# A change to a kernel

A Trainium2 kernel in Tile for eight cores. Each change is traced through the code before it is run; then its result is given, and at the end why.

## The reference

~~~python
import math
import jax
import jax.numpy as jnp
from jax import lax
import numpy as np
D_MODEL = 1024
BATCH = 1
SEQ = 2048
DEPTH = 1
GDN_HEADS = 8
GDN_HEAD_DIM = 128
GDN_WIDTH = GDN_HEADS * GDN_HEAD_DIM
GDN_CONV = 4
CHUNK = 64
CONV_WIDTH = 1024
SHORT_CONV = 3
MIX_WIDTH = GDN_WIDTH + CONV_WIDTH
EPS = 1e-6
PROJ_SPLITS = (
    3 * GDN_WIDTH,
    GDN_WIDTH,
    GDN_HEADS,
    GDN_HEADS,
    CONV_WIDTH,
    CONV_WIDTH,
    CONV_WIDTH,
    CONV_WIDTH,
)
PROJ_WIDTH = sum(PROJ_SPLITS)
kernel_name = "hybrid_gdn_shortconv_block"
def rmsnorm(x, w):
    xf = x.astype(jnp.float32)
    xf = xf * lax.rsqrt(jnp.mean(xf * xf, axis=-1, keepdims=True) + EPS)
    return (xf * w.astype(jnp.float32)).astype(x.dtype)
def l2norm(x):
    return x * lax.rsqrt(jnp.sum(x * x, axis=-1, keepdims=True) + EPS)
def causal_depthwise_conv(x, w):
    K = w.shape[0]
    L = x.shape[1]
    xp = jnp.pad(x, ((0, 0), (K - 1, 0), (0, 0)))
    return sum(xp[:, j:j + L] * w[j] for j in range(K))
def gated_delta_rule_chunked(q, k, v, g, beta):
    Bsz, L, H, DK = q.shape
    DV = v.shape[-1]
    n = L // CHUNK
    def chunks(t):
        return t.reshape(Bsz, n, CHUNK, H, -1).transpose(0, 3, 1, 2, 4)
    q, k, v = chunks(q), chunks(k), chunks(v)
    g = g.reshape(Bsz, n, CHUNK, H).transpose(0, 3, 1, 2)
    beta = beta.reshape(Bsz, n, CHUNK, H).transpose(0, 3, 1, 2)
    g = jnp.cumsum(g, axis=-1)
    causal = jnp.tril(jnp.ones((CHUNK, CHUNK), dtype=bool))
    strict = jnp.tril(jnp.ones((CHUNK, CHUNK), dtype=bool), k=-1)
    decay = jnp.exp(jnp.where(causal, g[..., :, None] - g[..., None, :], -jnp.inf))
    k_beta = k * beta[..., None]
    v_beta = v * beta[..., None]
    A = jnp.where(strict, jnp.einsum('bhnid,bhnjd->bhnij', k_beta, k) * decay, 0.0)
    eye = jnp.eye(CHUNK, dtype=q.dtype)
    rhs = jnp.concatenate([v_beta, k_beta * jnp.exp(g)[..., None]], axis=-1)
    sol = lax.linalg.triangular_solve(eye + A, rhs, left_side=True, lower=True,
                                      unit_diagonal=True)
    u = sol[..., :DV]
    w = sol[..., DV:]
    attn_intra = jnp.where(causal, jnp.einsum('bhnid,bhnjd->bhnij', q, k) * decay, 0.0)
    g_last = g[..., -1]
    k_state = k * jnp.exp(g_last[..., None] - g)[..., None]
    q_decay = q * jnp.exp(g)[..., None]
    def step(S, inp):
        qd, w_c, u_c, a_c, ks, gl = inp
        v_new = u_c - jnp.einsum('bhck,bhkv->bhcv', w_c, S)
        o = jnp.einsum('bhck,bhkv->bhcv', qd, S) + jnp.einsum('bhij,bhjv->bhiv', a_c, v_new)
        S = S * jnp.exp(gl)[..., None, None] + jnp.einsum('bhck,bhcv->bhkv', ks, v_new)
        return S, o
    xs = tuple(jnp.moveaxis(t, 2, 0) for t in (q_decay, w, u, attn_intra, k_state, g_last))
    S0 = jnp.zeros((Bsz, H, DK, DV), dtype=q.dtype)
    _, o = lax.scan(step, S0, xs)
    return o.transpose(1, 0, 3, 2, 4).reshape(Bsz, L, H, DV)
def hybrid_layer(x, norm_in_w, w_in, conv_qkv_w, A_log, dt_bias, gdn_norm_w,
                 conv_w, conv_b, w_out):
    Bsz, L, _ = x.shape
    h = rmsnorm(x, norm_in_w)
    proj = h @ w_in
    split_at = [int(i) for i in np.cumsum(PROJ_SPLITS)[:-1]]
    qkv, z_g, b_g, a_g, gate_b, gate_c, h_c, z_c = jnp.split(proj, split_at, axis=-1)
    qkv = jax.nn.silu(causal_depthwise_conv(qkv, conv_qkv_w))
    q, k, v = jnp.split(qkv, 3, axis=-1)
    shp = (Bsz, L, GDN_HEADS, GDN_HEAD_DIM)
    q = l2norm(q.reshape(shp).astype(jnp.float32)) * (GDN_HEAD_DIM ** -0.5)
    k = l2norm(k.reshape(shp).astype(jnp.float32))
    v = v.reshape(shp).astype(jnp.float32)
    beta = jax.nn.sigmoid(b_g.astype(jnp.float32))
    g = -jnp.exp(A_log.astype(jnp.float32)) * jax.nn.softplus(
        a_g.astype(jnp.float32) + dt_bias.astype(jnp.float32))
    o = gated_delta_rule_chunked(q, k, v, g, beta).astype(x.dtype)
    o = rmsnorm(o, gdn_norm_w) * jax.nn.silu(z_g.reshape(shp))
    o = o.reshape(Bsz, L, GDN_WIDTH)
    y_c = gate_b * (causal_depthwise_conv(gate_c * h_c, conv_w) + conv_b)
    y_c = y_c * jax.nn.silu(z_c)
    mix = jnp.concatenate([o, y_c], axis=-1)
    return x + mix @ w_out
def setup_float32(seed: int = 0) -> dict:
    key = jax.random.key(0)
    ks = jax.random.split(key, 12)
    f32 = jnp.float32
    x = jax.random.normal(ks[0], (BATCH, SEQ, D_MODEL), f32)
    norm_in_w = 1.0 + 0.02 * jax.random.normal(ks[1], (DEPTH, D_MODEL), f32)
    w_in = jax.random.normal(ks[2], (DEPTH, D_MODEL, PROJ_WIDTH), f32) * D_MODEL ** -0.5
    conv_qkv_w = jax.random.normal(ks[3], (DEPTH, GDN_CONV, 3 * GDN_WIDTH), f32) * GDN_CONV ** -0.5
    A_log = jnp.log(jax.random.uniform(ks[4], (DEPTH, GDN_HEADS), f32, minval=1.0, maxval=16.0))
    dt = jnp.exp(jax.random.uniform(ks[5], (DEPTH, GDN_HEADS), f32,
                                    minval=math.log(1e-3), maxval=math.log(1e-1)))
    dt_bias = dt + jnp.log(-jnp.expm1(-dt))
    gdn_norm_w = 1.0 + 0.02 * jax.random.normal(ks[6], (DEPTH, GDN_HEAD_DIM), f32)
    conv_w = jax.random.normal(ks[7], (DEPTH, SHORT_CONV, CONV_WIDTH), f32) * SHORT_CONV ** -0.5
    conv_b = 0.01 * jax.random.normal(ks[8], (DEPTH, CONV_WIDTH), f32)
    w_out = jax.random.normal(ks[9], (DEPTH, MIX_WIDTH, D_MODEL), f32) * MIX_WIDTH ** -0.5
    final_norm_w = 1.0 + 0.02 * jax.random.normal(ks[10], (D_MODEL,), f32)
    return {"x": x, "norm_in_w": norm_in_w, "w_in": w_in, "conv_qkv_w": conv_qkv_w,
            "A_log": A_log, "dt_bias": dt_bias, "gdn_norm_w": gdn_norm_w,
            "conv_w": conv_w, "conv_b": conv_b, "w_out": w_out,
            "final_norm_w": final_norm_w}
def reference_float32(x, norm_in_w, w_in, conv_qkv_w, A_log, dt_bias, gdn_norm_w,
              conv_w, conv_b, w_out, final_norm_w):
    for layer in range(DEPTH):
        x = hybrid_layer(x, norm_in_w[layer], w_in[layer], conv_qkv_w[layer],
                         A_log[layer], dt_bias[layer], gdn_norm_w[layer],
                         conv_w[layer], conv_b[layer], w_out[layer])
    return rmsnorm(x, final_norm_w)
_drawn_inputs = setup_float32
def setup_float32(seed=0):
    import zlib
    import numpy as np
    out = dict(_drawn_inputs(seed))
    spreads = {}
    factors = {'norm_in_w': 2.811, 'gdn_norm_w': 7.763, 'conv_b': 8.0, 'final_norm_w': 2.923}
    for name, (base, spread) in spreads.items():
        noise = np.random.default_rng([zlib.crc32(name.encode()), seed]).standard_normal(out[name].shape)
        drawn = base * np.exp(spread * noise) if base else spread * noise
        out[name] = jnp.asarray(drawn.astype(out[name].dtype))
    for name, factor in factors.items():
        out[name] = (out[name] * factor).astype(out[name].dtype)
    return out
def setup_inputs():
    return {k: jnp.asarray(v).astype(jnp.bfloat16) for k, v in setup_float32(0).items()}
def reference(**inputs):
    out = reference_float32(**{k: v.astype(jnp.float32) for k, v in inputs.items()})
    return jax.tree.map(lambda v: v.astype(jnp.bfloat16), out)
~~~

## The kernel

This version passes the check below. Lines that stand in the diff are not repeated here, as marked.

~~~python
from concourse import mybir
import concourse.bass as bass
BF = mybir.dt.bfloat16
F32 = mybir.dt.float32
I32 = mybir.dt.int32
AF = mybir.ActivationFunctionType
OP = mybir.AluOpType
GROUPS = [list(range(8))]
EPS = 1e-6
def input_shard_spec():
    return {}
def bc(ap, axis, n):
    u = ap.unsqueeze(axis)
    shp = list(u.shape)
    shp[axis] = n
    return u.to_broadcast(shp)
def kernel(tc, ins, outs):
    nc = tc.nc
    out = outs[0]
    x = ins["x"][0]
    w_in = ins["w_in"][0].rearrange("(k p) c -> p k c", p=128)
    w_out = ins["w_out"][0].rearrange("(k p) c -> p k c", p=128)
    cq = ins["conv_qkv_w"][0]
    cw = ins["conv_w"][0]
    pid = nc.sync.partition_id()
    from contextlib import ExitStack
    with ExitStack() as es:
        cst = es.enter_context(tc.sbuf_pool(name="cst", bufs=1))
        big = es.enter_context(tc.sbuf_pool(name="big", bufs=4))
        wk = es.enter_context(tc.sbuf_pool(name="wk", bufs=2))
        ps = es.enter_context(tc.psum_pool(name="ps", bufs=2))
        def mm(o, l, r, start=True, stop=True, **kw):
# ... lines 33 to 39 stand in the diff
        loadx(0)
        loadx(1)
        COLS = [0, 1024, 2048, 3072, 6160, 5136, 4112, 7184]
        W = [cst.tile([128, 8, 128], BF, name=f"w{i}") for i in range(8)]
        def loadw(i):
            return nc.sync.dma_start(out=W[i][:], in_=w_in[:, :, bass.ds(pid * 128 + COLS[i], 128)])
        loadw(1)
        loadw(0)
        prm = cst.tile([32, 128], BF, name="prm")
        nc.vector.memset(prm[:], 0.0)
        prn = cst.tile([32, 128], BF, name="prn")
        nc.vector.memset(prn[:], 0.0)
        nc.scalar.dma_start(out=prn[0:8, :], in_=ins["norm_in_w"][0].rearrange("(k p) -> k p", p=128))
        nc.scalar.dma_start(out=prn[8:9, :], in_=ins["gdn_norm_w"][:, :])
        wab = cst.tile([128, 8, 16], BF, name="wab")
        nc.scalar.dma_start(out=wab[:], in_=w_in[:, :, 4096:4112])
        dtb = cst.tile([128, 8], BF, name="dtb")
# ... lines 57 to 62 stand in the diff
        nc.gpsimd.iota(ii[:], [[1, 128]], base=0, channel_multiplier=0)
        xi = cst.tile([128, 128], I32, name="xi")
        nc.vector.tensor_tensor(out=xi[:], in0=ji[:], in1=ii[:], op=OP.bitwise_xor)
        pairi = cst.tile([128, 128], I32, name="pairi")
        identf = cst.tile([128, 128], F32, name="identf")
        nc.vector.tensor_tensor(out=identf[:], in0=ji[:], in1=ii[:], op=OP.is_equal)
        ident = cst.tile([128, 128], BF, name="ident")
        nc.vector.tensor_copy(out=ident[:], in_=identf[:])
        uincl = cst.tile([128, 128], F32, name="uincl")
        nc.vector.tensor_tensor(out=uincl[:], in0=ji[:], in1=ii[:], op=OP.is_le)
        lstr = cst.tile([128, 128], F32, name="lstr")
        nc.vector.tensor_tensor(out=lstr[:], in0=ji[:], in1=ii[:], op=OP.is_gt)
        uinb = cst.tile([128, 128], BF, name="uinb")
        nc.vector.tensor_copy(out=uinb[:], in_=uincl[:])
        ustr = cst.tile([128, 128], F32, name="ustr")
        nc.vector.tensor_tensor(out=ustr[:], in0=ji[:], in1=ii[:], op=OP.is_lt)
        xu = cst.tile([128, 128], F32, name="xu")
        nc.vector.tensor_tensor(out=xu[:], in0=xi[:], in1=ustr[:], op=OP.mult)
        onef = cst.tile([128, 128], F32, name="onef")
        nc.vector.memset(onef[:], 1.0)
        oneb = cst.tile([128, 1], BF, name="oneb")
# ... lines 84 to 113 stand in the diff
        mine = [cst.tile([128, 2, 8, 64], BF, name=f"mine{h}") for h in range(2)]
        ev = [big.tile([128, 8, 8, 64], BF, tag="big", name=f"ev{s}") for s in range(4)]
# ... lines 116 to 123 stand in the diff
                order(nc.gpsimd.tensor_copy(out=m, in_=m), dep)
            with tc.collective(replica_groups=GROUPS, shared_outs=[ev[s][:]], sems=1, stream=f"ag{s}") as cc:
# ... lines 126 to 159 stand in the diff
            cc.wait_inc(recv, inc, acquire=[gall[:]])
        gather(1, gi)
        order(loadw(2), mine_inst[0])
        nc.sync.dma_start(out=prm[8:20, :], in_=cq[:, :].rearrange("j (b c) -> j b c", b=3)[:, :, bass.ds(pid * 128, 128)])
        nc.sync.dma_start(out=prm[20:23, :], in_=cw[:, bass.ds(pid * 128, 128)])
        nc.sync.dma_start(out=prm[23:24, :], in_=ins["conv_b"][:, bass.ds(pid * 128, 128)])
        order(loadw(3), gi)
        for i in range(4, 8):
            loadw(i)
        def late_loads(dep):
            fnw2 = cst.tile([128, 512], BF, name="fnw2")
            xr = [cst.tile([128, 512], BF, name=f"xr{q}") for q in range(4)]
            wo = cst.tile([128, 16, 1024], BF, name="wo")
            for i in (2, 3, 0, 1):
                order(nc.sync.dma_start(out=wo[:, 4 * i:4 * i + 4, :], in_=w_out[:, 4 * i:4 * i + 4, :]), dep)
            for hf in range(2):
                pr, sl = slice(hf * 64, hf * 64 + 64), slice(hf * 512, hf * 512 + 512)
                order(nc.sync.dma_start(out=fnw2[pr, :], in_=ins["final_norm_w"][sl].unsqueeze(0).to_broadcast([64, 512])), dep)
# ... lines 178 to 190 stand in the diff
                for s in range(2):
# ... lines 192 to 226 stand in the diff
        def cqw(b, j):
            return par_t[:, 8 + j * 3 + b:9 + j * 3 + b]
# ... lines 229 to 242 stand in the diff
            for kb in range(8):
                proj_last[0] = mm(p[:], W[blk][:, kb, :], ev[sb][:, :, kb, :], start=(kb == 0), stop=(kb == 7))
                if kb % 2 == 1:
                    yield
        prevP = [None, None, None]
        prevC = [None]
        Sb_prev = [None]
        st = [dict() for _ in range(4)]
        def genA(sb):
            d = st[sb]
            kq = d["kq"] = wk.tile([128, 4, 2, 128], BF, name="kq")
            kT = d["kT"] = wk.tile([128, 4, 128], BF, name="kT")
            vT = d["vT"] = wk.tile([128, 4, 128], BF, name="vT", bufs=1)
            dst = [kq[:, :, 1, :], kT[:], vT[:]]
            for b in (1, 0, 2):
                r = []
                yield from proj(b, sb, r)
                P = wk.tile([128, 515], BF, name=f"P{b}")
                if sb == 0:
                    nc.gpsimd.memset(P[:, 0:3], 0.0)
                else:
                    nc.gpsimd.tensor_copy(out=P[:, 0:3], in_=prevP[b][:, 512:515])
                prevP[b] = P
                nc.scalar.activation(out=P[:, 3:515], in_=r[0][:], func=AF.Copy)
                t = [wk.tile([128, 512], BF, name=f"t{j}") for j in range(4)]
                for j in range(4):
                    nc.vector.tensor_scalar(out=t[j][:], in0=P[:, j:j + 512], scalar1=cqw(b, j), scalar2=None, op0=OP.mult)
                    if j % 2 == 1:
                        yield
                nc.vector.tensor_tensor(out=t[0][:], in0=t[0][:], in1=t[1][:], op=OP.add)
                nc.vector.tensor_tensor(out=t[2][:], in0=t[2][:], in1=t[3][:], op=OP.add)
                yield
                nc.vector.tensor_tensor(out=t[0][:], in0=t[0][:], in1=t[2][:], op=OP.add)
                silu(dst[b], t[0][:].rearrange("p (n t) -> p n t", n=4))
                yield
        def genZ(sb):
            r = []
            yield from proj(3, sb, r)
            sz = st[sb]["sz"] = wk.tile([128, 512], BF, name="sz")
            silu(sz[:], r[0][:])
            yield
        def par(t, l, odd):
            b = 2 ** l
            return t.rearrange("p n (m e b) -> p n m e b", e=2, b=b)[:, :, :, odd, :]
        def genB(sb):
            d = st[sb]
            kq, kT, vT = d["kq"], d["kT"], d["vT"]
            cs = slice(sb * 4, sb * 4 + 4)
            qT = kq[:, :, 1, :]
            k2 = wk.tile([128, 4, 128], BF, tag="sq", name="k2")
            q2 = wk.tile([128, 4, 128], BF, tag="sq", name="q2")
            nc.scalar.activation(out=k2[:], in_=kT[:], func=AF.Square)
            nc.gpsimd.tensor_tensor(out=q2[:], in0=qT, in1=qT, op=OP.mult)
            qd = wk.tile([128, 4, 128], BF, name="qd")
            nc.gpsimd.tensor_tensor(out=qd[:], in0=qT, in1=EGB[:, cs, :], op=OP.mult)
            yield
            pss = ps.tile([128, 8], F32, tag="g", name="pss")
            for n in range(4):
                mm(pss[:, n:n + 1], k2[:, n, :], oneb[:])
                mm(pss[:, 4 + n:5 + n], q2[:, n, :], oneb[:])
            sq = wk.tile([128, 4], F32, name="sqq")
            nc.vector.tensor_scalar(out=sq[:], in0=pss[:, 4:8], scalar1=EPS, scalar2=128.0 * 128.0 * EPS, op0=OP.add, op1=OP.mult)
            sk = wk.tile([128, 4], F32, name="sk")
            nc.vector.tensor_scalar(out=sk[:], in0=pss[:, 0:4], scalar1=EPS, scalar2=None, op0=OP.add)
            rk = wk.tile([128, 4], F32, name="rk")
            nc.gpsimd.tensor_tensor(out=rk[:], in0=sk[:], in1=nh[:, 0:4], op=OP.pow)
            vk = wk.tile([128, 4, 2, 128], BF, name="vk")
            UAK = wk.tile([128, 4, 3, 128], BF, name="UAK")
            yield
            rc = wk.tile([128, 4], F32, name="rc")
            nc.vector.reciprocal(out=rc[:], in_=sk[:])
            cn = wk.tile([128, 4], F32, name="cn")
            cnb = wk.tile([128, 4], BF, name="cnb")
            ce = wk.tile([128, 4], F32, name="ce")
            cv = wk.tile([128, 4], F32, name="cv")
            nc.vector.scalar_tensor_tensor(out=cnb[:], in0=rc[:], scalar=-1.0, in1=beta[:, cs], op0=OP.mult, op1=OP.mult)
            pcb = ps.tile([128, 4, 128], F32, tag="g", name="pcb")
            for n in range(4):
                mm(pcb[:, n, :], cnb[:, n:n + 1].to_broadcast([128, 128]), ident[:])
            nc.vector.scalar_tensor_tensor(out=cn[:], in0=rc[:], scalar=-1.0, in1=beta[:, cs], op0=OP.mult, op1=OP.mult)
            nc.vector.tensor_tensor(out=ce[:], in0=cn[:], in1=eg3[:, 0, cs], op=OP.mult)
            yield
            nc.vector.tensor_tensor(out=kq[:, :, 0, :], in0=pcb[:], in1=kT[:], op=OP.mult)
            nc.vector.tensor_tensor(out=cv[:], in0=rk[:], in1=beta[:, cs], op=OP.mult)
            yield
            for n2 in range(2):
                pkk = ps.tile([128, 2, 2, 128], F32, tag="g", name="pkk")
                for m in range(2):
                    n = n2 * 2 + m
                    mm(pkk[:, m], kT[:, n, :], kq[:, n])
                nc.vector.tensor_tensor(out=UAK[:, n2 * 2:n2 * 2 + 2, 0:2, :], in0=pkk[:], in1=bc(DT[:, sb * 4 + n2 * 2:sb * 4 + n2 * 2 + 2, :], 2, 2), op=OP.mult)
                yield
            Um = [wk.tile([128, 4, 128], BF, name=f"Um{l}", bufs=1) for l in range(7)]
            R = wk.tile([128, 4, 128], BF, name="R")
            T = wk.tile([128, 4, 128], BF, name="T")
            nc.vector.tensor_tensor(out=Um[0][:], in0=UAK[:, :, 0, :], in1=bc(msk[0][:], 1, 4), op=OP.mult)
            nc.vector.tensor_tensor(out=R[:], in0=Um[0][:], in1=bc(ident[:], 1, 4), op=OP.add)
            for l in range(1, 7):
                nc.gpsimd.tensor_tensor(out=Um[l][:], in0=UAK[:, :, 0, :], in1=bc(msk[l][:], 1, 4), op=OP.mult)
            yield
            nc.vector.transpose(out=T[:].rearrange("p a b -> p (a b)"), in_=R[:].rearrange("p a b -> p (a b)"))
            ptk = ps.tile([128, 2, 4, 128], BF, tag="g", name="ptk")
            for n in range(4):
                nc.tensor.transpose(ptk[:, 0, n, :], kT[:, n, :], ident[:])
                nc.tensor.transpose(ptk[:, 1, n, :], vT[:, n, :], ident[:])
            yield
            for n in range(4):
                nc.scalar.activation(out=UAK[:, n, 2, :], in_=ptk[:, 0, n, :], func=AF.Copy, scale=eg3[:, 1, sb * 4 + n:sb * 4 + n + 1])
                nc.scalar.activation(out=vk[:, n, 1, :], in_=ptk[:, 0, n, :], func=AF.Copy, scale=ce[:, n:n + 1])
                nc.scalar.activation(out=vk[:, n, 0, :], in_=ptk[:, 1, n, :], func=AF.Copy, scale=cv[:, n:n + 1])
                if n % 2 == 1:
                    yield
            for l in range(1, 7):
                b = 2 ** l
                nb = 64 // b
                Et = E[l - 1]
                pe_ = ps.tile([128, 4, nb, b], F32, tag="lev", bufs=1, name="pe_")
                for n in range(4):
                    mm(pe_[:, n], Um[l][:, n, :], par(T[:], l, 0)[:, n])
                idb = bc(ident[:].rearrange("p (m e b) -> p m e b", e=2, b=b)[:, :, 0, :], 1, 4)
                nc.vector.tensor_tensor(out=par(Et[:], l, 0), in0=pe_[:], in1=idb, op=OP.add)
                yield
                ptr = ps.tile([128, 2, 4, nb, b], F32, tag="levtr", bufs=1, name="ptr")
                for n in range(4):
                    if l < 6:
                        mm(ptr[:, 1, n], R[:, n, :], par(Et[:], l, 0)[:, n])
                for n in range(4):
                    mm(ptr[:, 0, n], Et[:, n, :], par(R[:], l, 1)[:, n])
                if l < 6:
                    nc.scalar.activation(out=par(T[:], l, 0).rearrange("p n m b -> p (n m) b"), in_=ptr[:, 1].rearrange("p n m b -> p (n m) b"), func=AF.Copy)
                nc.scalar.activation(out=par(R[:], l, 1).rearrange("p n m b -> p (n m) b"), in_=ptr[:, 0].rearrange("p n m b -> p (n m) b"), func=AF.Copy)
                yield
            uw = wk.tile([128, 4, 2, 128], BF, name="uw")
            for n2 in range(2):
                puw = ps.tile([128, 2, 2, 128], F32, tag="g", name="puw")
                for m in range(2):
                    n = n2 * 2 + m
                    mm(puw[:, m], R[:, n, :], vk[:, n])
                nc.scalar.activation(out=uw[:, n2 * 2:n2 * 2 + 2], in_=puw[:], func=AF.Copy)
                yield
            QP = wk.tile([128, 4, 128], BF, name="QP")
            MT = wk.tile([128, 4, 128], BF, name="MT")
            for n2 in range(2):
                pqm = ps.tile([128, 2, 2, 128], F32, tag="g", name="pqm")
                s2 = slice(n2 * 2, n2 * 2 + 2)
                for m in range(2):
                    n = n2 * 2 + m
                    mm(pqm[:, m], uw[:, n, 1, :], UAK[:, n, 1:3, :])
                nc.vector.tensor_tensor(out=QP[:, s2, :], in0=pqm[:, :, 0, :], in1=qd[:, s2, :], op=OP.add)
                nc.scalar.activation(out=MT[:, s2, :], in_=pqm[:, :, 1, :], func=AF.Copy)
                yield
            d.update(sq=sq, UAK=UAK, uw=uw, QP=QP, MT=MT)
        def genC(sb):
            d = st[sb]
            UAK, uw, QP, MT = d["UAK"], d["uw"], d["QP"], d["MT"]
            po = ps.tile([128, 4, 128], F32, tag="o", bufs=1, name="po")
            for n in range(4):
                c = sb * 4 + n
                Sb = Sb_prev[0]
                if c < 15:
                    pS = ps.tile([128, 128], F32, tag="S", bufs=1, name="pS")
                    mm(pS[:], UAK[:, n, 2, :], uw[:, n, 0, :], start=True, stop=(c == 0))
                    Sn = wk.tile([128, 128], BF, name="Sn")
                    if c == 0:
                        nc.vector.tensor_copy(out=Sn[:], in_=pS[:])
                        nc.vector.tensor_copy(out=Sf[:], in_=pS[:])
                    else:
                        mm(pS[:], MT[:, n, :], Sb[:], start=False, stop=True)
                        nc.vector.scalar_tensor_tensor(out=Sn[:], in0=Sf[:], scalar=eg3[:, 2, c:c + 1], in1=pS[:], op0=OP.mult, op1=OP.add)
                        nc.vector.scalar_tensor_tensor(out=Sf[:], in0=Sf[:], scalar=eg3[:, 2, c:c + 1], in1=pS[:], op0=OP.mult, op1=OP.add)
                    Sb_prev[0] = Sn
                mm(po[:, n, :], uw[:, n, 0, :], UAK[:, n, 1, :], start=True, stop=(c == 0))
                if c > 0:
                    mm(po[:, n, :], Sb[:], QP[:, n, :], start=False, stop=True)
                yield
            sz = d["sz"]
            o2 = wk.tile([128, 4, 128], BF, tag="sq", name="o2")
            nc.scalar.activation(out=o2[:], in_=po[:], func=AF.Square)
            oz = wk.tile([128, 512], BF, name="oz", bufs=1)
            nc.vector.scalar_tensor_tensor(out=oz[:], in0=po[:].rearrange("p a b -> p (a b)"), scalar=gnw, in1=sz[:], op0=OP.mult, op1=OP.mult)
            yield
            pso = ps.tile([128, 8], F32, tag="g", name="pso")
            for n in range(4):
                mm(pso[:, n:n + 1], o2[:, n, :], oneb[:])
            mo = wk.tile([128, 4], F32, name="mo")
            nc.vector.tensor_tensor(out=mo[:], in0=pso[:, 0:4], in1=d["sq"][:], op=OP.add)
            yield
            ro = wk.tile([128, 4], F32, name="ro")
            nc.gpsimd.tensor_tensor(out=ro[:], in0=mo[:], in1=nh[:, 0:4], op=OP.pow)
            rob = wk.tile([128, 4], BF, name="rob")
            nc.vector.tensor_scalar(out=rob[:], in0=ro[:], scalar1=float(128.0 ** 0.5), scalar2=None, op0=OP.mult)
            yield
            pro = ps.tile([128, 512], F32, tag="g", name="pro")
            for n in range(4):
                mm(pro[:, n * 128:n * 128 + 128], rob[:, n:n + 1].to_broadcast([128, 128]), ident[:])
            nc.vector.tensor_tensor(out=mixslice(mixo, sb), in0=pro[:], in1=oz[:], op=OP.mult)
            yield
            a2a(allo[sb], mixo[sb], f"ao{sb}")
        def genD(sb):
            r = []
            yield from proj(4, sb, r)
            hc = wk.tile([128, 512], BF, name="hc", bufs=1)
            nc.scalar.activation(out=hc[:], in_=r[0][:], func=AF.Copy)
            yield from proj(5, sb, r)
            C = wk.tile([128, 514], BF, name="C")
            if sb == 0:
                nc.gpsimd.memset(C[:, 0:2], 0.0)
            else:
                nc.gpsimd.tensor_copy(out=C[:, 0:2], in_=prevC[0][:, 512:514])
            prevC[0] = C
            nc.vector.tensor_tensor(out=C[:, 2:514], in0=r[1][:], in1=hc[:], op=OP.mult)
            yield
            t = [wk.tile([128, 512], BF, name=f"ct{j}", tag=f"t{j}") for j in range(3)]
            nc.vector.tensor_scalar(out=t[0][:], in0=C[:, 0:512], scalar1=cww(0), scalar2=cbb, op0=OP.mult, op1=OP.add)
            nc.vector.tensor_scalar(out=t[1][:], in0=C[:, 1:513], scalar1=cww(1), scalar2=None, op0=OP.mult)
            yield
            nc.vector.tensor_scalar(out=t[2][:], in0=C[:, 2:514], scalar1=cww(2), scalar2=None, op0=OP.mult)
            nc.vector.tensor_tensor(out=t[0][:], in0=t[0][:], in1=t[1][:], op=OP.add)
            yield
            nc.vector.tensor_tensor(out=t[0][:], in0=t[0][:], in1=t[2][:], op=OP.add)
            yield from proj(6, sb, r)
            y = wk.tile([128, 512], BF, name="y", bufs=1)
            nc.vector.tensor_tensor(out=y[:], in0=r[2][:], in1=t[0][:], op=OP.mult)
            yield from proj(7, sb, r)
            szc = wk.tile([128, 512], BF, name="szc", bufs=1)
            silu(szc[:], r[3][:])
            nc.vector.tensor_tensor(out=mixslice(mixc, sb), in0=y[:], in1=szc[:], op=OP.mult)
            yield
            a2a(allc[sb], mixc[sb], f"ac{sb}")
        def a2a(dst, src, name):
            with tc.collective(replica_groups=GROUPS, shared_outs=[dst[:]], sems=1, stream=name) as cc:
                (recv,) = cc.sems
                inc = cc.remote_dma_broadcast_einops(dst[:], src[:], remote_sem=recv, rearrange="R P S F -> S P R F")
                cc.wait_inc(recv, inc, acquire=[dst[:]])
        def send_out(og, yo, name):
            with tc.collective(replica_groups=GROUPS, shared_outs=[og[:]], sems=1, stream=name) as cc:
                (recv,) = cc.sems
                inc = cc.remote_dma_broadcast_einops(og[:], yo, remote_sem=recv, repeat="R p f -> S p R f")
                cc.wait_inc(recv, inc, acquire=[og[:]])
        def rms_scale(total_ap):
            s2 = wk.tile([128, 1], F32, name="s2")
            nc.vector.tensor_scalar(out=s2[:], in0=total_ap, scalar1=1.0 / 1024, scalar2=EPS, op0=OP.mult, op1=OP.add)
            s3 = wk.tile([128, 1], F32, name="s3")
            nc.gpsimd.tensor_tensor(out=s3[:], in0=s2[:], in1=nh[:, 0:1], op=OP.pow)
            return s3
        def genO(q):
            p = ps.tile([128, 512], F32, tag="proj", name="pout")
            for src, base in ((allc[q], 8), (allo[q], 0)):
                for r in range(8):
                    for hf in range(2):
                        mm(p[hf * 64:hf * 64 + 64, :], src[:, r, :], wo[:, base + r, hf * 512:hf * 512 + 512], start=(base == 8 and r == 0), stop=(base == 0 and r == 7))
                    if r % 2 == 1:
                        yield
            yt = wk.tile([128, 512], F32, tag="yt", name="yt2", bufs=1)
            nc.vector.tensor_tensor(out=yt[:], in0=p[:], in1=xr[q][:], op=OP.add)
            s1 = wk.tile([128, 1], F32, name="s1")
            nc.scalar.activation(out=junk[:, 0:512], in_=yt[:], func=AF.Square, accum_out=s1[:])
            yield
            pt1 = ps.tile([128, 1], F32, tag="g", name="pt1")
            mm(pt1[:], pair[:], s1[:])
            s3 = rms_scale(pt1[:])
            yield
            yo = wk.tile([128, 512], BF, tag="yo", name="yo2", bufs=1)
            nc.vector.scalar_tensor_tensor(out=yo[:], in0=yt[:], scalar=s3[:], in1=fnw2[:], op0=OP.mult, op1=OP.mult)
            og = big.tile([128, 8, 512], BF, tag="big", name=f"ogq{q}")
            send_out(og, yo[:], f"ogq{q}")
            for hf in range(2):
                nc.sync.dma_start(out=out[0, q * 512:q * 512 + 512, hf * 512:hf * 512 + 512].rearrange("(r p) d -> p r d", p=64), in_=og[hf * 64:hf * 64 + 64, :, :])
            yield
        def run(*gens):
            live = [[g, 0, n] for g, n in gens]
            while live:
                live.sort(key=lambda e: (e[1] + 0.5) / e[2])
                e = live[0]
                try:
                    next(e[0])
                    e[1] += 1
                except StopIteration:
                    live.remove(e)
        def seq(*gs):
# ... lines 523 to 532 stand in the diff
        run((genB(0), nB), (seq(genA(1), genZ(0), genD(0)), nA + nZ + nD))
        run((genB(1), nB), (genC(0), nC), (seq(genA(2), genZ(1), genD(1)), nA + nZ + nD))
        run((genB(2), nB), (genC(1), nC), (seq(genA(3), genO(0), genZ(2), genD(2)), nA + nZ + nD + nO))
        run((genB(3), nB), (genC(2), nC), (seq(genO(1), genZ(3), genD(3)), nZ + nD + nO))
        run((genC(3), nC), (genO(2), nO))
        run((genO(3), nO))
~~~

## The check

Each version is built for the chip and then run in the instruction-level simulator with its race detector on. The run must end, and the outputs must be finite and agree with the reference within bounds. A version can fail by a data race, a semaphore race, a deadlock, NaN or inf, wrong values, a read of memory that it has not written, or a refusal by the build. The simulator fills memory that was never written with NaN and refuses most reads of bytes that still belong to an earlier tile. Tile gives a tile its slot at its first write; tiles of one tag take their slots in the order in which the code first writes them, while other ready work may be reordered; a deadlock over slots is found when the kernel is built.

## Change 1, to the kernel above

~~~diff
--- before.py
+++ after.py
@@ -33,7 +33,7 @@
             return nc.tensor.matmul(o, lhsT=l, rhs=r, start=start, stop=stop, **kw)
         warm = cst.tile([128, 1], F32, name="warm")
         nc.vector.memset(warm[:], 0.0)
-        nc.scalar.activation(out=warm[:], in_=warm[:], func=AF.Softplus)
+        nc.scalar.activation(out=warm[:], in_=warm[:], func=AF.Ln, bias=1.0)
         xt = [wk.tile([128, 1024], BF, tag="yt", name="xt0", bufs=1), wk.tile([128, 1024], BF, tag="oz", name="xt1", bufs=1)]
         def loadx(h):
             nc.sync.dma_start(out=xt[h][:], in_=x.rearrange("(s q) d -> s q d", s=4)[2 * h:2 * h + 2, bass.ds(pid * 64, 64), :])
@@ -57,6 +57,11 @@
         nc.scalar.dma_start(out=dtb[:], in_=ins["dt_bias"][:, :].to_broadcast([128, 8]))
         alg = cst.tile([128, 8], BF, name="alg")
         nc.scalar.dma_start(out=alg[:], in_=ins["A_log"][:, :].to_broadcast([128, 8]))
+        def order(inst, dep, sync=True):
+            tc.add_manual_dep(inst.ins, dep.ins.name, mybir.DependencyInfo(mybir.DependencyClass.Sync if sync else mybir.DependencyClass.NoSync, mybir.DependencyReason.DATA), reason="order")
+        ET = mybir.EngineType
+        man = ExitStack()
+        man.enter_context(tc.manual_schedule(engines={ET.PE, ET.DVE, ET.Activation}))
         ji = cst.tile([128, 128], I32, name="ji")
         ii = cst.tile([128, 128], I32, name="ii")
         nc.gpsimd.iota(ji[:], [[0, 128]], base=0, channel_multiplier=1)
@@ -84,30 +89,18 @@
         nc.vector.memset(oneb[:], 1.0)
         nh = cst.tile([128, 8], F32, name="nh")
         nc.vector.memset(nh[:], -0.5)
-        epst = cst.tile([128, 1], F32, name="epst")
-        nc.vector.memset(epst[:], EPS)
         pair = cst.tile([128, 128], F32, name="pair")
         nc.vector.tensor_single_scalar(out=pairi[:], in_=xi[:], scalar=63, op=OP.bitwise_and)
         pair_inst = nc.vector.tensor_scalar(out=pair[:], in0=pairi[:], scalar1=0.0, scalar2=None, op0=OP.is_equal)
-        gl = []
-        for l in range(8):
-            t = cst.tile([128, 128], BF, name=f"gge{l}")
-            nc.vector.tensor_scalar(out=t[:], in0=xu[:], scalar1=float(2 ** l), scalar2=None, op0=OP.is_ge)
-            gl.append(t)
-        msk = []
-        for l in range(7):
-            t = cst.tile([128, 128], BF, name=f"msk{l}")
-            nc.vector.tensor_tensor(out=t[:], in0=gl[l][:], in1=gl[l + 1][:], op=OP.subtract)
-            msk.append(t)
-        E = []
-        for l in range(1, 7):
-            t = cst.tile([128, 4, 128], BF, name=f"E{l}")
-            nc.gpsimd.tensor_copy(out=t[:], in_=bc(ident[:], 1, 4))
-            E.append(t)
+        oh = cst.tile([128, 16], BF, name="oh")
+        ohi = cst.tile([128, 16], I32, name="ohi")
+        nc.vector.tensor_single_scalar(out=ohi[:], in_=xi[:, 0:16], scalar=15, op=OP.bitwise_and)
+        nc.vector.tensor_scalar(out=oh[:], in0=ohi[:], scalar1=0.0, scalar2=None, op0=OP.is_equal)
+        gv3 = cst.tile([128, 112], F32, name="gv3")
+        nc.vector.memset(gv3[:], 0.0)
         pn = ps.tile([128, 32], BF, tag="g", name="pn")
         nc.tensor.transpose(pn[:], prn[:], ident[0:32, 0:32])
         nw = cst.tile([128, 16], F32, name="nw")
-        nc.vector.tensor_copy(out=nw[:], in_=pn[:, 0:16])
         gnw = nw[:, 8:9]
         ss = cst.tile([128, 2], F32, name="ss")
         rstd = cst.tile([128, 2], F32, name="rstd")
@@ -116,8 +109,6 @@
         junk = cst.tile([128, 1024], BF, name="junk")
         pg = ps.tile([128, 2, 16], F32, tag="o", bufs=1, name="pg")
         mine_inst = []
-        def order(inst, dep, sync=True):
-            tc.add_manual_dep(inst.ins, dep.ins.name, mybir.DependencyInfo(mybir.DependencyClass.Sync if sync else mybir.DependencyClass.NoSync, mybir.DependencyReason.DATA), reason="order")
         def gather(s, dep=None):
             if dep is not None:
                 m = mine[s // 2][0:1, s % 2, 0, 0:1]
@@ -126,34 +117,55 @@
                 (recv,) = cc.sems
                 inc = cc.remote_dma_broadcast_einops(ev[s][:].rearrange("p r k t -> p r (k t)"), mine[s // 2][:, s % 2].rearrange("p k t -> p (k t)"), remote_sem=recv, repeat="R p f -> S p R f")
                 cc.wait_inc(recv, inc, acquire=[ev[s][:]])
+        pt = [None, None]
+        def square(h):
+            nc.scalar.activation(out=junk[:], in_=xt[h][:], func=AF.Square, accum_out=ss[:, h:h + 1])
+        def rms(h):
+            nc.vector.tensor_scalar(out=ss[:, h:h + 1], in0=ss[:, h:h + 1], scalar1=1.0 / 1024, scalar2=EPS, op0=OP.mult, op1=OP.add)
+            return nc.gpsimd.tensor_tensor(out=rstd[:, h:h + 1], in0=ss[:, h:h + 1], in1=nh[:, 0:1], op=OP.pow)
+        xs = [wk.tile([128, 1024], BF, tag="yo", name="xs0", bufs=1), junk]
+        def scale(h):
+            nc.vector.tensor_scalar(out=xs[h][:], in0=xt[h][:], scalar1=rstd[:, h:h + 1], scalar2=None, op0=OP.mult)
+            pt[h] = ps.tile([128, 8, 128], BF, tag="g", name=f"pt{h}")
+            for kb in range(8):
+                nc.tensor.transpose(pt[h][:, kb, :], xs[h][:, kb * 128:(kb + 1) * 128], ident[:])
+        def norm(h, s):
+            mine_inst.append(nc.vector.tensor_tensor(out=mine[h][:, s], in0=pt[h][:, :, s * 64:s * 64 + 64], in1=bc(nw[:, 0:8], 2, 64), op=OP.mult))
+        square(0)
+        square(1)
+        rms(0)
+        scale(0)
+        rsi = rms(1)
+        nc.vector.tensor_copy(out=nw[:], in_=pn[:, 0:16])
+        norm(0, 0)
+        gather(0)
+        scale(1)
+        norm(0, 1)
+        norm(1, 0)
+        norm(1, 1)
         for h in range(2):
-            nc.scalar.activation(out=junk[:], in_=xt[h][:], func=AF.Square, accum_out=ss[:, h:h + 1])
-            ssi = nc.vector.tensor_scalar(out=ss[:, h:h + 1], in0=ss[:, h:h + 1], scalar1=1.0 / 1024, scalar2=EPS, op0=OP.mult, op1=OP.add)
-            order(ssi, pair_inst, False)
-            nc.gpsimd.tensor_tensor(out=rstd[:, h:h + 1], in0=ss[:, h:h + 1], in1=nh[:, 0:1], op=OP.pow)
-            xs = wk.tile([128, 1024], BF, tag="yo", name="xs", bufs=1)
-            nc.vector.tensor_scalar(out=xs[:], in0=xt[h][:], scalar1=rstd[:, h:h + 1], scalar2=None, op0=OP.mult)
-            pt = ps.tile([128, 8, 128], BF, tag="g", name="pt")
-            for kb in range(8):
-                nc.tensor.transpose(pt[:, kb, :], xs[:, kb * 128:(kb + 1) * 128], ident[:])
-            for s in range(2):
-                mine_inst.append(nc.vector.tensor_tensor(out=mine[h][:, s], in0=pt[:, :, s * 64:s * 64 + 64], in1=bc(nw[:, 0:8], 2, 64), op=OP.mult))
-                if h == 0 and s == 0:
-                    gather(0)
             for kb in range(8):
                 for s in range(2):
                     mm(pg[s * 64:s * 64 + 64, h, :], mine[h][:, s, kb, :], wab[:, kb, :], start=(kb == 0), stop=(kb == 7))
+        E = []
+        for l in range(1, 7):
+            t = cst.tile([128, 4, 128], BF, name=f"E{l}")
+            order(nc.gpsimd.tensor_copy(out=t[:], in_=bc(ident[:], 1, 4)), rsi, False)
+            E.append(t)
         negA = cst.tile([128, 8], F32, name="negA")
-        pre = cst.tile([128, 2, 8], F32, name="pre")
+        nc.scalar.activation(out=negA[:], in_=alg[:], func=AF.Exp)
+        pre = cst.tile([128, 2, 16], F32, name="pre")
+        ab = cst.tile([128, 2, 16], F32, name="ab")
         gsend = cst.tile([128, 8, 2, 2], F32, name="gsend")
         gall = cst.tile([128, 8, 2, 2], F32, name="gall")
-        nc.vector.tensor_tensor(out=pre[:], in0=pg[:, :, 8:16], in1=bc(dtb[:], 1, 2), op=OP.add)
-        sp = nc.scalar.activation(out=pre[:], in_=pre[:], func=AF.Softplus)
-        th = cst.tile([128, 2, 8], F32, name="th")
-        order(nc.scalar.activation(out=negA[:], in_=alg[:], func=AF.Exp), sp, False)
-        nc.scalar.activation(out=th[:], in_=pg[:, :, 0:8], func=AF.Tanh, scale=0.5)
-        gi = nc.vector.scalar_tensor_tensor(out=gsend[:, :, :, 1].rearrange("p s h -> p h s"), in0=pre[:], scalar=-1.0, in1=bc(negA[:], 1, 2), op0=OP.mult, op1=OP.mult)
-        nc.vector.tensor_scalar(out=gsend[:, :, :, 0].rearrange("p s h -> p h s"), in0=th[:], scalar1=0.5, scalar2=0.5, op0=OP.mult, op1=OP.add)
+        nc.vector.tensor_scalar(out=pre[:, :, 0:8], in0=pg[:, :, 0:8], scalar1=-1.0, scalar2=None, op0=OP.mult)
+        nc.vector.tensor_tensor(out=pre[:, :, 8:16], in0=pg[:, :, 8:16], in1=bc(dtb[:], 1, 2), op=OP.add)
+        nc.vector.scalar_tensor_tensor(out=ab[:], in0=pre[:], scalar=-1.0, in1=pre[:], op0=OP.mult, op1=OP.max)
+        nc.scalar.activation(out=ab[:], in_=ab[:], func=AF.Exp, scale=-1.0)
+        nc.scalar.activation(out=ab[:], in_=ab[:], func=AF.Ln, bias=1.0)
+        nc.vector.scalar_tensor_tensor(out=pre[:], in0=pre[:], scalar=0.0, in1=ab[:], op0=OP.max, op1=OP.add)
+        nc.scalar.activation(out=gsend[:, :, :, 0].rearrange("p s h -> p h s"), in_=pre[:, :, 0:8], func=AF.Exp, scale=-1.0)
+        gi = nc.vector.scalar_tensor_tensor(out=gsend[:, :, :, 1].rearrange("p s h -> p h s"), in0=pre[:, :, 8:16], scalar=-1.0, in1=bc(negA[:], 1, 2), op0=OP.mult, op1=OP.mult)
         with tc.collective(replica_groups=GROUPS, shared_outs=[gall[:]], sems=1, stream="gate") as cc:
             (recv,) = cc.sems
             inc = cc.remote_dma_broadcast_einops(gall[:].rearrange("p r h k -> p r (h k)"), gsend[:].rearrange("p r h k -> p r (h k)"), remote_sem=recv, rearrange="R P S F -> S P R F")
@@ -178,13 +190,24 @@
                 for q in range(4):
                     order(nc.sync.dma_start(out=xr[q][pr, :], in_=x[bass.ds(pid * 64 + q * 512, 64), sl]), dep)
             return fnw2, xr, wo
+        gl = []
+        for l in range(8):
+            t = cst.tile([128, 128], BF, name=f"gge{l}")
+            nc.vector.tensor_scalar(out=t[:], in0=xu[:], scalar1=float(2 ** l), scalar2=None, op0=OP.is_ge)
+            gl.append(t)
+        msk = []
+        for l in range(7):
+            t = cst.tile([128, 128], BF, name=f"msk{l}")
+            nc.vector.tensor_tensor(out=t[:], in0=gl[l][:], in1=gl[l + 1][:], op=OP.subtract)
+            msk.append(t)
         beta = cst.tile([128, 16], F32, name="beta")
-        gv = cst.tile([128, 16], F32, name="gv")
+        gv = gv3[:, 0:16]
         DT = cst.tile([128, 16, 128], BF, name="DT")
         EGB = cst.tile([128, 16, 128], BF, name="EGB")
         eg3 = cst.tile([128, 3, 16], F32, name="eg3")
         gc = cst.tile([128, 16], F32, name="gc")
         exps = []
+        dts = []
         def genG():
             pgp = ps.tile([128, 2, 2, 4, 2], F32, tag="g", name="pgp")
             for h in range(2):
@@ -192,35 +215,55 @@
                     for e in range(2):
                         q = slice(s * 64, s * 64 + 64)
                         mm(pgp[e * 64:e * 64 + 64, h, s], identf[:, q], gall[:, e::2, h, :])
-            nc.vector.tensor_copy(out=gv[:].rearrange("p (h s m) -> p h s m", h=2, s=2), in_=pgp[:, :, :, :, 1])
+            for o in (0, 64, 96):
+                nc.vector.tensor_copy(out=gv3[:, o:o + 16].rearrange("p (h s m) -> p h s m", h=2, s=2), in_=pgp[:, :, :, :, 1])
             nc.vector.tensor_copy(out=beta[:].rearrange("p (h s m) -> p h s m", h=2, s=2), in_=pgp[:, :, :, :, 0])
+            yield
+            pgT = ps.tile([112, 128], F32, tag="g", name="pgT")
+            mm(pgT[:], gv3[:], uincl[:])
             pgc = ps.tile([128, 3, 16], F32, tag="g", name="pgc")
-            mm(pgc[:, 0, :], uincl[:], gv[:])
-            mm(pgc[:, 1, :], lstr[:], gv[:])
-            mm(pgc[:, 2, :], onef[:], gv[:])
+            mm(pgc[:, 0, :], uincl[:], gv)
+            mm(pgc[:, 1, :], lstr[:], gv)
+            mm(pgc[:, 2, :], onef[:], gv)
+            gT = cst.tile([112, 128], BF, name="gT")
+            gr = cst.tile([112, 128], F32, name="gr")
+            nc.vector.tensor_copy(out=gT[:], in_=pgT[:])
+            nc.vector.tensor_tensor(out=gr[64:112], in0=pgT[64:112], in1=gT[64:112], op=OP.subtract)
+            nc.vector.tensor_copy(out=gT[64:112], in_=gr[64:112])
+            nc.vector.tensor_tensor(out=gT[96:112], in0=gr[96:112], in1=gT[96:112], op=OP.subtract)
             nc.vector.tensor_copy(out=gc[:], in_=pgc[:, 0, :])
             exps.append(nc.scalar.activation(out=eg3[:], in_=pgc[:], func=AF.Exp))
             yield
             for sb in range(4):
                 cs = slice(sb * 4, sb * 4 + 4)
-                pe = ps.tile([128, 4, 128], F32, tag="g", name="pe")
+                pe = ps.tile([128, 4, 128], F32, tag=["lev", "levtr", "S", "o"][sb], bufs=1, name="pe")
                 for n in range(4):
                     c = sb * 4 + n
-                    mm(pe[:, n, :], gv[:, c:c + 1].to_broadcast([128, 128]), uincl[:])
-                dm = wk.tile([128, 4, 128], F32, tag="dm", name="dm", bufs=1)
-                for n in range(4):
-                    c = sb * 4 + n
-                    nc.vector.tensor_scalar(out=dm[:, n, :], in0=pe[:, n, :], scalar1=gc[:, c:c + 1], scalar2=0.0, op0=OP.subtract, op1=OP.min)
-                dtmp = wk.tile([128, 4, 128], BF, tag="sq", name="dtmp")
+                    mm(pe[:, n, :], oh[0:112, c:c + 1].to_broadcast([112, 128]), gT[:])
+                dm = wk.tile([128, 4, 128], F32, tag="dm", name="dm", bufs=2)
+                nc.vector.tensor_tensor(out=dm[:], in0=pe[:], in1=bc(gc[:, cs], 2, 128), op=OP.subtract)
+                nc.gpsimd.tensor_single_scalar(out=dm[:], in_=dm[:], scalar=0.0, op=OP.min)
+                dtmp = wk.tile([128, 4, 128], BF, tag=["sq", "sq", "R", "T"][sb], name="dtmp")
                 exps.append(nc.scalar.activation(out=EGB[:, cs, :], in_=pe[:], func=AF.Exp))
                 exps.append(nc.scalar.activation(out=dtmp[:], in_=dm[:], func=AF.Exp))
-                nc.vector.tensor_tensor(out=DT[:, cs, :], in0=dtmp[:], in1=bc(uinb[:], 1, 4), op=OP.mult)
+                dts.append(dtmp)
+                yield
+            for sb in range(4):
+                nc.vector.tensor_tensor(out=DT[:, sb * 4:sb * 4 + 4, :], in0=dts[sb][:], in1=bc(uinb[:], 1, 4), op=OP.mult)
                 yield
         def silu(out, in_):
             act = nc.scalar.activation(out=out, in_=in_, func=AF.Silu)
             for e in exps:
                 order(act, e, False)
-        pp = ps.tile([128, 32], BF, tag="o", bufs=1, name="pp")
+        Sf = cst.tile([128, 128], F32, name="Sf")
+        mixo = [cst.tile([128, 8, 64], BF, name=f"mixo{q}") for q in range(4)]
+        mixc = [cst.tile([128, 8, 64], BF, name=f"mixc{q}") for q in range(4)]
+        allo = [cst.tile([128, 8, 64], BF, name=f"allo{q}") for q in range(4)]
+        allc = [cst.tile([128, 8, 64], BF, name=f"allc{q}") for q in range(4)]
+        def mixslice(m, sb):
+            return m[sb][:].rearrange("p s t -> p (s t)")
+        proj_last = [None]
+        pp = ps.tile([128, 32], BF, tag="g", name="pp")
         nc.tensor.transpose(pp[:], prm[:], ident[0:32, 0:32])
         par_t = cst.tile([128, 32], F32, name="par_t")
         nc.vector.tensor_copy(out=par_t[:], in_=pp[:])
@@ -229,14 +272,6 @@
         def cww(j):
             return par_t[:, 20 + j:21 + j]
         cbb = par_t[:, 23:24]
-        Sf = cst.tile([128, 128], F32, name="Sf")
-        mixo = [cst.tile([128, 8, 64], BF, name=f"mixo{q}") for q in range(4)]
-        mixc = [cst.tile([128, 8, 64], BF, name=f"mixc{q}") for q in range(4)]
-        allo = [cst.tile([128, 8, 64], BF, name=f"allo{q}") for q in range(4)]
-        allc = [cst.tile([128, 8, 64], BF, name=f"allc{q}") for q in range(4)]
-        def mixslice(m, sb):
-            return m[sb][:].rearrange("p s t -> p (s t)")
-        proj_last = [None]
         def proj(blk, sb, res):
             p = ps.tile([128, 512], F32, tag="proj", name="pj")
             res.append(p)
@@ -523,10 +558,12 @@
             for g in gs:
                 yield from g
         nA, nZ, nB, nC, nD, nO, nG = 27, 5, 26, 8, 23, 11, 5
-        for _ in genG():
+        g, a = genG(), genA(0)
+        for who in "gagaaggggaaaagaaaaaaaaaaaagaaaaaaaaagg":
+            next(g if who == "g" else a, None)
+        for _ in a:
             pass
-        for _ in genA(0):
-            pass
+        man.close()
         gather(2, proj_last[0])
         fnw2, xr, wo = late_loads(proj_last[0])
         gather(3, proj_last[0])
~~~

### Trace

1. The hunks, in order.
- Warm-up: Softplus becomes `AF.Ln, bias=1.0` on `warm`.
- `order` moves up; `man.enter_context(tc.manual_schedule(...))` fixes program order on PE, DVE and Activation.
- Constants: `epst` goes; `oh`, `ohi`, `gv3` come; `gl`/`msk`/`E` move; the `nw` copy moves.
- Norm: split into `square`, `rms`, `scale`, `norm`; `xs[1]` is `junk`; PSUM tag "g" holds `pn`, `pt0`, `pt1`.
- Gates: softplus and sigmoid are rebuilt from Exp and Ln; `pre` widens to [128,2,16], `ab` is new, `th` goes.
- `genG`: `pgT`, `gT`, `gr` are new; `pe` takes tags lev, levtr, S, o; `dm` gets 2 slots; `dtmp` takes tags sq, sq, R, T; the DT products come last.
- `pp` moves from tag "o" to "g"; `Sf`, mix and all tiles move up.
- Driver: a string interleaves `genG` and `genA(0)`; then `man.close()`.

2. Warm-up and names. `warm` is memset before it is read, and ScalarE takes an immediate bias by the Trainium skill's page "ScalarE: Activation LUTs". `epst` and `th` have no remaining reader in the printed lines. `order` needs only `tc` and `mybir`. `gv` is now `gv3[:, 0:16]`, and its uses drop the `[:]`.

3. Does the norm phase stall in program order? DVE order: rms(0), scale(0), rms(1), `nw` copy, norm(0,0), scale(1), norm(0,1), norm(1,0), norm(1,1). PE order: `pn`, eight `pt0`, eight `pt1`, the `pg` matmuls. With two "g" slots, `pn` takes slot 0, `pt0` slot 1, and `pt1` needs slot 0 back. The release is `nc.vector.tensor_copy(out=nw[:], in_=pn[:, 0:16])`, which stands before scale(1) and waits only for `pn`. Every norm comes after that copy, so `nw` is written before it is read. No cycle.

4. Can `junk` be overwritten too soon? square(0) and square(1) write it on ScalarE; scale(1) writes it on DVE and the `pt1` transposes read it. scale(1) reads `rstd[:, 1:2]`, which derives from square(1)'s accumulator output, and Tile also tracks the write-after-write. `genO` reuses it much later. Closed.

5. Are moved reads written first? `mine[0][:, 1]` is written by norm(0,1), before `gather(1, gi)`; `mine_inst[0]` is still norm(0,0). The dropped order between `ssi` and `pair_inst` was NoSync and both are DVE work; `pair` is read only in `genO`. The `E` copies gain a NoSync edge from `rsi`, same engine, already issued in code. `msk` reads `gl`, and `gl` reads `xu`, both earlier.

6. Gate values. `pre[:, :, 0:8]` = -b and `pre[:, :, 8:16]` = a + dt_bias. `ab` = max(-pre, pre) = |pre|, then exp(-|pre|), then ln(1+.). `pre` = max(pre, 0) + ab, which is softplus. `gsend[..., 0]` = exp(-softplus(-b)) = sigmoid(b). `gi` gives -softplus(a+dt_bias)·exp(A_log). Both halves of `pre` are written before the full read. The loss for small exp(-|x|) in 1+x is about 1e-7 over that term, about 1e-4 relative at 1e-3: harmless. Correct.

7. Split cumulative sum. `gv3` is zeroed, then columns 0:16, 64:80 and 96:112 receive g. `pgT[i,t]` = sum over p≤t of gv3[p,i], with M=112 and `pgT` [112,128]. `gT` first holds the bf16 rounding. `gr[64:112]` = pgT - gT is the first residual; `gT[64:112]` becomes its rounding; `gT[96:112]` = gr - gT is the second residual. Rows 0:16 are high, 64:80 middle, 96:112 low; 16:64 and 80:96 are zero.
`oh[p,j]` is 1 where (p xor j)&15 = 0, so p ≡ j mod 16. For c=0 rows 0,16,...,96 add up: high, 0, 0, 0, middle, 0, low. For c=7: 7, 71 and 103 count. For c=15: 15, 79 and 111, the last inside 0:112. The sum is the full cumulative g. No row is unwritten, since `tensor_copy(out=gT[:], in_=pgT[:])` fills all 112.

8. Operand legality. The `gr` subtraction has one PSUM input and one SBUF input; the last has both SBUF inputs at partition 96, one quadrant. `oh` and `gT` are both bf16 with 112 contraction rows, both starting at partition 0. `dm` is SBUF, so GpSimd's `min` does not touch PSUM. `bc(gc[:, cs], 2, 128)` is [128,4,128], matching `pe` and `dm`; sign is pe - gc as before. Four starts in one bank write disjoint columns, none accumulating later, so a cleared bit does no harm under the Trainium skill's page "PSUM — Partial Sum Buffer".

9. The driver string. `genA` yields 8 per block (4 in proj, 2 in the multiplies, 2 after), 24 in all. `genG` yields 1 + 1 + 4 + 4 = 10. The string has g: 1, 1, 4, 1, 1, 2 = 10, so the tenth `next` traces DT for sb 3 before its yield. It has a: 1+2+4+12+9 = 28, enough for 24 and the end; spare calls return None. All of DT is traced before `genB(0)`.
Silu: the first comes at the eighth `next` of a; seven precede the g after "aaaa". All nine `exps` are in the list by then.

10. Slot cycle in `genG`? "g" continues: `pp` takes `pt0`'s slot (freed by norm(0,1)), `pgp` takes `pt1`'s (norm(1,1)), `pgT` takes `pp`'s (freed by the `par_t` copy), `pgc` takes `pgp`'s (gv3 and beta copies). Each releasing DVE line precedes, in DVE order, any DVE line that needs the new tile. `pp` waits on `prm`'s DMAs, which hang on `mine_inst[0]`, not on PE's later work.
`pe` sb 3 needs tag "o" from `pg`, whose last reader is the `pre` pair. lev, levtr and S are fresh. `dm` trip 3 waits for the exp of `dm` 0; that ScalarE line is earlier in program order and needs only GpSimd's min. The dtmps use both sq slots and one each of R and T; DT reads free them before `genB(0)`. The pgp matmuls stand before the first proj on PE and wait for `gall`, whose sender waits on no proj. No cycle.

11. Space, in bytes per partition. cst: W 16384, wo 32768, mix and all tiles 16384, DT and EGB 8192, E 6144, gge and msk 3840, mine 4096, xr and fnw2 5120, junk 2048, index tiles 2048, masks and pair 4096, gT and gr 768, Sf 512, the rest 2454: 104854. big: 4 × 8192 = 32768. wk: kq, vk, uw, dm 4096 each; kT, sz, sq, qd, R, T, QP, MT 2048 each; UAK 6144, Um 7168, t 8192, P 6180, oz, yt, yo 6144, C 2056, vT, hc, y, szc 4096, Sn 512, smalls 344: 73604. Total 211226. Rounding each slot to 32 bytes adds about 900, giving 212128. About 208 KiB is left on trn2, so it fits by under 1 KiB. PSUM: g 2, proj 2, o, S, lev, levtr: 8 banks.

12. Weighing. No fault survives. The narrowest points are the SBUF total and program order on three engines. The riskiest new access is `gT[64:112]` rewritten in place after `gr` reads it; `tensor_copy(out=gT[64:112], in_=gr[64:112])` on in-order DVE, with Tile's waits, closes it. Residual doubt sits with builder rounding of SBUF slots. The forecast is a pass.

Verdict before the run: it passes the check (chance of passing: 82 in 100).

### Result

The version passed the check.

## Why change 1 passed

A near version produced NaN or inf:

~~~text
concourse.bass_interp.WorkerFailure: Worker process crashed during simulation: 1 (exit code 1), 2 (exit code 1), 3 (exit code 1), 4 (exit code 1), 5 (exit code 1), 6 (exit code 1), 7 (exit code 1), 8 (exit code 1)
Worker 1 raised bass_rust.NonfiniteError: dt.float32@dm_401_set:[[512, 128], [1, 512]]_acted has 734 nonfinite elements, 1.1199951171875%
(The other workers' errors are in this exception's `raised`, and on stderr.)
~~~

From that version to this one:

~~~diff
--- before.py
+++ after.py
@@ -243,4 +243,5 @@
                 dm = wk.tile([128, 4, 128], F32, tag="dm", name="dm", bufs=2)
                 nc.vector.tensor_tensor(out=dm[:], in0=pe[:], in1=bc(gc[:, cs], 2, 128), op=OP.subtract)
+                nc.gpsimd.tensor_single_scalar(out=dm[:], in_=dm[:], scalar=0.0, op=OP.min)
                 dtmp = wk.tile([128, 4, 128], BF, tag=["sq", "sq", "R", "T"][sb], name="dtmp")
                 exps.append(nc.scalar.activation(out=EGB[:, cs, :], in_=pe[:], func=AF.Exp))
@@ -249,5 +250,5 @@
                 yield
             for sb in range(4):
-                nc.vector.tensor_tensor(out=DT[:, sb * 4:sb * 4 + 4, :], in0=dts[sb][:], in1=bc(uinb[:], 1, 4), op=OP.min)
+                nc.vector.tensor_tensor(out=DT[:, sb * 4:sb * 4 + 4, :], in0=dts[sb][:], in1=bc(uinb[:], 1, 4), op=OP.mult)
                 yield
         def silu(out, in_):
~~~

The easiest place to break is `dtmp`: `AF.Exp` runs over all 128x128 pairs, masked ones included. `pe` minus `gc` is g_t - g_p. Every step of g is negative, so on and above the diagonal (t >= p) it is at most zero apart from rounding. Below it (t < p) it is positive and can pass the point, near 88.7, where fp32 exp overflows. The new line `nc.gpsimd.tensor_single_scalar(out=dm[:], in_=dm[:], scalar=0.0, op=OP.min)` caps it, so exp is at most 1 and the product with `uinb` gives finite zeros there. The kernel before the change had the same cap as `scalar2=0.0, op0=OP.subtract, op1=OP.min`.

The near version dropped that line and put `op=OP.min` against `uinb` after the exponential. By arithmetic an infinite entry would come out as 0 from that min, but the run stopped first. Worker 1's message names a `dm` tile, suffix `_acted`: 734 nonfinite of 128 x 512 = 65536 elements, 1.12%, and the only activation that reads `dm` is the `dtmp` Exp. Deciding rule, from the message and the stated check: a nonfinite activation result on the way fails even if a later line would remove it. Min after Exp, or the multiply without the cap (inf times 0 is NaN), on a chip: not run.

The trace in hindsight. One clause is false: step 10 says that `prm`'s DMAs hang on `mine_inst[0]`, but `order(loadw(2), mine_inst[0])` puts that edge on `loadw(2)` alone; its conclusion, that they wait on no later PE work, stands. Step 9 (ten `genG` yields, 28 calls of a) and step 10 (slots of "g") test the order and slots, which change most. Step 11's 211226 bytes recounts exactly, as does its rounding of about 900. The gap is step 8: it tests `min` only for engine legality, never for what Exp does without it, so overflow was left unexamined, and step 12 names `gT[64:112]` as riskiest instead. The result settles the doubt over builder rounding of SBUF slots: the build fitted. `epst` and `th` in step 2 rest on printed lines only.

To carry over. When a subtraction and clamp feeding a masked exponential are split or moved, check that the clamp still stands before the exponential on every element, masked ones included, since a later mask or min does not stop a nonfinite value from being reported.
